# A change to a kernel

A Trainium2 kernel in raw Bass. Each change is traced through the code before it is run; then its result is given, and at the end why.

## The inputs

From the reference program:

~~~python
D_MODEL = 1024
BATCH = 1
SEQ = 512
DEPTH = 2
HEAD_DIM = 64
MLA_HEADS = 8
MLA_NOPE = 64
MLA_ROPE = 32
MLA_V = 64
MLA_Q_LORA = 384
MLA_KV_LORA = 256
ROPE_THETA = 10000.0
SWA_HEADS = 8
SWA_KV_HEADS = 2
SWA_WINDOW = 128
REL_BUCKETS = 32
REL_MAX_DIST = 128
FOX_HEADS = 16
D_FF = 4 * D_MODEL
D_PLE = 256
BLOCK_Q = 128
DN_ALPHA = (2 * DEPTH) ** 0.25
DN_BETA = (8 * DEPTH) ** -0.25
NORM_EPS = 1e-5
NEG_INF = -1e30
N_EVEN = (DEPTH + 1) // 2
N_ODD = DEPTH // 2
EVEN_SPLIT = (MLA_Q_LORA, MLA_KV_LORA, MLA_ROPE, SWA_HEADS * HEAD_DIM,
              SWA_KV_HEADS * HEAD_DIM, SWA_KV_HEADS * HEAD_DIM)
EVEN_IN = MLA_Q_LORA + MLA_KV_LORA + MLA_ROPE + (SWA_HEADS + 2 * SWA_KV_HEADS) * HEAD_DIM
EVEN_MIX = MLA_HEADS * MLA_V + SWA_HEADS * HEAD_DIM
ODD_SPLIT = (FOX_HEADS * HEAD_DIM, FOX_HEADS * HEAD_DIM, FOX_HEADS * HEAD_DIM, FOX_HEADS)
ODD_IN = 3 * FOX_HEADS * HEAD_DIM + FOX_HEADS
ODD_MIX = FOX_HEADS * HEAD_DIM
DEPTH_2 = 1
CHUNK = 64
N_BRANCH = 4
def setup_inputs(seed=0):
    out = dict(first_inputs(seed))
    for name, value in second_inputs(seed + 1).items():
        if name != "x":
            out[name + "_2"] = value
    return out
def setup_inputs(seed=0):
    import zlib
    import numpy as np
    out = dict(_drawn_inputs(seed))
    spreads = {}
    factors = {'ev_q_norm': 8.0,
     'ev_kv_norm': 8.0,
     'ev_sinks': 59.196,
     'ple_b_gate': 5.858,
     'norm_mem_2': 4.621,
     'rel_bias': 3.662,
     'hgrn_norm_2': 4.006,
     'pool_scale_2': 2.9}
    for name, (base, spread) in spreads.items():
        noise = np.random.default_rng([zlib.crc32(name.encode()), seed]).standard_normal(out[name].shape)
        drawn = base * np.exp(spread * noise) if base else spread * noise
        out[name] = __import__('jax').numpy.asarray(drawn.astype(out[name].dtype))
    for name, factor in factors.items():
        out[name] = (out[name] * factor).astype(out[name].dtype)
    return out
~~~

## The kernel

This version passes the check below. Parts that the changes do not touch are left out, as marked.

~~~python
import itertools
import math
from contextlib import ExitStack
import numpy as np
import concourse.bass as bass
from concourse import mybir
F32, F32R, BF16, I32 = mybir.dt.float32, mybir.dt.float32r, mybir.dt.bfloat16, mybir.dt.int32
ALU, ACT, AX = mybir.AluOpType, mybir.ActivationFunctionType, mybir.AxisListType
P = 128
T = 512
D = 1024
DT = D // P
# ... lines 13 to 63 left out
SEMS = """const_in x_in0 x_in1 x_in2 x_in3 x_cpa x_cpd small_in relb_in band_out band_in decay_out decay_in decay2_in y_out p_in xt ident x_hi x_lo zeroed misc
 misc_free sq kr rs_ln rs_exp rsq norm n_hi n_lo v_half scores score_free biased rowmax probs probs_n ptrans
 ptev pv o_hi o_lo sinkexp bandv sum7 sum8 mean cen sqr var ln_t x_new h_relu h_sq h_hi h_lo fl fox_c chain_d
# ... lines 67 to 69 left out
def program(nc, known, t):
    cnt = Counts(known)
    ctx = ExitStack()
    with ctx:
# ... lines 74 to 140 left out
        RTB = {"cq": [at(f"RTQ{c}", [P, T], F32, acc_at + 10240 + 2048 * c) for c in range(3)]}
        RTB["ckv"] = [at(f"RTK{c}", [P, T], F32, xh_at + 16384 + 8192 + 2048 * c) for c in range(3)]
# ... lines 143 to 368 left out
            return HEAD0[kind] // 2 + g
        def score_read(n):
            return "biased" if n // 8 in BIASED else "score_free"
        def exp_read(n):
            return "probs" if n // 8 in BIASED else "score_free"
        def pe_scores(pe, kind, g, qb):
            ns = [item(kind, 2 * g + e, qb) for e in range(2)]
            ks = keys(kind, qb)
            lo = (ks[0] - qb + 1) * P if kind == "swa" else 0
            w = len(ks) * P
            plain = kind in ("swa", "mem")
            xs = [None, None]
            for e in range(2):
                if ns[e] >= 2:
                    wait(pe, score_read(ns[e] - 2), ns[e] - 2)
            if kind == "fox" and qb == 0:
                evac_of(pe, M_FOX + 3 * g)
                evac_of(pe, M_FOX + 3 * g + 1)
            if kind == "swa" and qb == 0:
                evac_of(pe, M_A["q", g])
            if kind == "mla" and qb == 0:
                evac_of(pe, M_A["uq", 2 * g])
                evac_of(pe, M_A["uq", 2 * g + 1])
                evac_of(pe, M_A["ukv", 2 * g])
                evac_of(pe, M_A["ukv", 2 * g + 1])
                pe.wait_ge(sem["chain_p"], cnt.value("chain_p", "krope"))
            for e in range(2):
                q, k, _ = operands(kind, 2 * g + e)
                xs[e] = pe.matmul(PB[2 + e][:, lo:lo + w], q[:, qb * P:qb * P + P], k[:, ks[0] * P:ks[0] * P + w], start=True, stop=plain)
                if plain:
                    done(xs[e], "scores", ns[e])
            if not plain:
                for e in range(2):
                    if kind == "dsa":
                        x = pe.matmul(PB[2 + e][:, 0:w], ID16[:], MSK[:, qb, 0:w], start=False, stop=True)
                    else:
                        x = pe.matmul(PB[2 + e][:, w - P:w], ID16[:], CA16[:], start=False, stop=True)
                    done(x, "scores", ns[e])
        def pe_transposes(pe, kind, g, qb):
            ks = keys(kind, qb)
            for e in range(2):
                n = item(kind, 2 * g + e, qb)
                pe.wait_ge(sem["probs_n"], cnt.value("probs_n", n))
                if n >= 2:
                    pe.wait_ge(sem["ptev"], cnt.value("ptev", n - 2))
                for c, _ in enumerate(ks):
                    x = pe.transpose(PB[4 + e][:, c * P:c * P + P], PR[:, e, c * P:c * P + P], ID[:])
                done(x, "ptrans", n)
        def pe_values(pe, kind, g):
            gp = pair_of(kind, g)
            vs = [operands(kind, 2 * g + e)[2] for e in range(2)]
            pe.wait_ge(sem["ptev"], cnt.value("ptev", item(kind, 2 * g + 1, TT - 1)))
            if kind == "fox":
                pe.wait_ge(sem["misc_free"], cnt.value("misc_free", ("vp", g)))
            if kind == "swa" and g == 0:
                pe.wait_ge(sem["misc_free"], cnt.value("misc_free", "vs"))
            if kind == "mla":
                pe.wait_ge(sem["misc_free"], cnt.value("misc_free", ("v4", g)))
            if gp >= 1:
                pe.wait_ge(sem["o_lo"], cnt.value("o_lo", gp - 1))
            parts = pv_parts(kind)
            seen = set()
            for c, (j, q0, q1) in enumerate(parts):
                first = c == 0
                if kind == "swa":
                    first = q0 not in seen
                    seen.add(q0)
                    lastp = not any(p[1] == q0 for p in parts[c + 1:])
                else:
                    lastp = c == len(parts) - 1
                for e in range(2):
                    x = pe.matmul(PB[6][e * 64:e * 64 + 64, q0 * P:q1 * P], vs[e](j), PT[:, e, j, q0 * P:q1 * P], start=first, stop=lastp)
            done(x, "pv", gp)
        def nothing(c):
            pass
        def steps_of(kinds, n_pairs):
            return [(kind, g, qb) for kind in kinds for g in range(n_pairs) for qb in range(TT)]
        def pe_attend(pe, kinds, n_pairs, between=nothing, start=None):
            steps = steps_of(kinds, n_pairs)
            pe_scores(pe, *steps[0])
            if start:
                start()
            for c, (kind, g, qb) in enumerate(steps):
                if c + 1 < len(steps):
                    pe_scores(pe, *steps[c + 1])
                if qb == 0 and c:
                    pe_values(pe, *steps[c - 1][:2])
                pe_transposes(pe, kind, g, qb)
                between(c)
            pe_values(pe, *steps[-1][:2])
        def dve_max(dve, kind, g, qb):
            for e in range(2):
                h = 2 * g + e
                n = item(kind, h, qb)
                ks = keys(kind, qb)
                w = len(ks) * P
                st = STAT[:, 8 + 4 * (n % 4):12 + 4 * (n % 4)]
                if kind in ("swa", "fox"):
                    lo = (ks[0] - qb + 1) * P if kind == "swa" else 0
                    if n >= 2:
                        wait(dve, exp_read(n - 2), n - 2)
                    if kind == "swa" and qb == 0:
                        dve.tensor_copy(SW[:, e, 256:257], SINK[:, h:h + 1])
                    dve.wait_ge(sem["scores"], cnt.value("scores", n))
                    if kind == "fox" and qb == e == 0:
                        dve.wait_ge(sem["decay_in" if g % 2 == 0 else "decay2_in"], 32 * (g // 2 + 1))
                    bias = BIAS[:, h, lo:lo + w] if kind == "swa" else BC[:, g % 2, e, 0:w]
                    least = SINK[:, h:h + 1] if kind == "swa" else 3e38
                    done(dve.tensor_tensor_reduce(SW[:, e, lo:lo + w], PB[2 + e][:, lo:lo + w], bias, 1.0, least,
                                                  ALU.add, ALU.min, st[:, 1:2]), "biased", n)
                else:
                    dve.wait_ge(sem["scores"], cnt.value("scores", n))
                    if n >= 4:
                        dve.wait_ge(sem["probs_n"], cnt.value("probs_n", n - 4))
                    done(dve.tensor_reduce(st[:, 1:2], PB[2 + e][:, 0:w], AX.X, ALU.min), "rowmax", n)
        def act_exp(act, kind, g, qb, e):
            h = 2 * g + e
            n = item(kind, h, qb)
            ks = keys(kind, qb)
            w = len(ks) * P
            st = STAT[:, 8 + 4 * (n % 4):12 + 4 * (n % 4)]
            if n >= 2:
                act.wait_ge(sem["ptrans"], cnt.value("ptrans", n - 2))
            if kind in ("swa", "fox"):
                lo = (ks[0] - qb + 1) * P if kind == "swa" else 0
                hi = 257 if kind == "swa" else w
                act.wait_ge(sem["biased"], cnt.value("biased", n))
                done(act.activation(PR[:, e, 0:hi - lo], SW[:, e, lo:hi], ACT.Exp, bias=st[:, 1:2], scale=-1.0,
                                    accum_out=st[:, 2:3]), "probs", n)
            else:
                act.wait_ge(sem["rowmax"], cnt.value("rowmax", n))
                done(act.activation(PR[:, e, 0:w], PB[2 + e][:, 0:w], ACT.Exp, bias=st[:, 1:2],
                                    scale=-1.0, accum_out=st[:, 2:3]), "score_free", n)
        def dve_normalise(dve, kind, g, qb):
            for e in range(2):
                n = item(kind, 2 * g + e, qb)
                w = len(keys(kind, qb)) * P
                st = STAT[:, 8 + 4 * (n % 4):12 + 4 * (n % 4)]
                wait(dve, exp_read(n), n)
                done(dve.reciprocal(st[:, 0:1], st[:, 2:3]), "chain_d", ("rec", n))
                dve.wait_ge(sem["chain_d"], cnt.value("chain_d", ("rec", n)))
                done(dve.tensor_scalar(PR[:, e, 0:w], PR[:, e, 0:w], st[:, 0:1], None, ALU.mult), "probs_n", n)
        def act_copy_transposed(act, kind, g, qb, e):
            gp = pair_of(kind, g)
            n = item(kind, 2 * g + e, qb)
            ks = keys(kind, qb)
            if gp >= 1 and qb == 0:
                act.wait_ge(sem["pv"], cnt.value("pv", gp - 1))
            act.wait_ge(sem["ptrans"], cnt.value("ptrans", n))
            done(act.activation(PT[:, e, ks[0]:ks[0] + len(ks), qb * P:qb * P + P],
                                PB[4 + e][:, 0:len(ks) * P].rearrange("p (j q) -> p j q", q=P), ACT.Copy), "ptev", n)
        def out_parts(kind):
            if kind in ("dsa", "mem"):
                br = 2 if kind == "dsa" else 3
                return YHI[br], YLO[br]
            return {"swa": (OSH, OSL), "mla": (OMH, OML), "fox": (XH, XL)}[kind]
        def act_out(act, kind, pair):
            gp = pair_of(kind, pair)
            tile = pair
            act.wait_ge(sem["pv"], cnt.value("pv", gp))
            done(act.activation(out_parts(kind)[0][:, tile], PB[6][:], ACT.Copy), "o_hi", gp)
        def dve_out(dve, kind, pair):
            gp = pair_of(kind, pair)
            tile = pair
            dve.wait_ge(sem["o_hi"], cnt.value("o_hi", gp))
            oh, ol = out_parts(kind)
            done(dve.tensor_tensor(ol[:, tile], PB[6][:], oh[:, tile].bitcast(F32), ALU.subtract), "o_lo", gp)
        def act_attend(act, kinds, n_pairs, between=nothing, start=None):
            steps = steps_of(kinds, n_pairs)
            for e in range(2):
                act_exp(act, *steps[0], e)
            if start:
                start()
            for c, (kind, g, qb) in enumerate(steps):
                if qb == 0 and c:
                    act_out(act, *steps[c - 1][:2])
                for e in range(2):
                    act_copy_transposed(act, kind, g, qb, e)
                    if c + 1 < len(steps):
                        act_exp(act, *steps[c + 1], e)
                between(c)
            act_out(act, *steps[-1][:2])
        def dve_attend(dve, kinds, n_pairs, between=nothing, last=True, start=None):
            steps = steps_of(kinds, n_pairs)
            dve_max(dve, *steps[0])
            if start:
                start()
            dve_normalise(dve, *steps[0])
            for c, (kind, g, qb) in enumerate(steps):
                if c + 1 < len(steps):
                    dve_max(dve, *steps[c + 1])
                if qb == 0 and c:
                    dve_out(dve, *steps[c - 1][:2])
                if c + 1 < len(steps):
                    dve_normalise(dve, *steps[c + 1])
                between(c)
            if last:
                dve_out(dve, *steps[-1][:2])
# ... lines 567 to 584 left out
        def rsqrt_act(act, key, width, eps, n=T, bufs=None):
            r = (bufs or (RS, TMP, VT))[0]
            act.wait_ge(sem["misc"], cnt.value("misc", ("var", key)))
            done(act.activation(r[:, 0:n], PB[7][:, 0:n], ACT.Ln, bias=eps[:], scale=1.0 / width), "rs_ln", key)
            act.wait_ge(sem["rs_ln"], cnt.value("rs_ln", key))
            done(act.activation(r[:, 0:n], r[:, 0:n], ACT.Exp, scale=-0.5), "rs_exp", key)
        def rsqrt_dve(dve, key, width, eps, n=T, bufs=None):
            r, v, q = bufs or (RS, TMP, VT)
            dve.wait_ge(sem["rs_ln"], cnt.value("rs_ln", key))
            done(dve.tensor_scalar(v[:, 0:n], PB[7][:, 0:n], 1.0 / width, eps, ALU.mult, ALU.add), "misc_free", ("var", key))
            dve.wait_ge(sem["rs_exp"], cnt.value("rs_exp", key))
            done(dve.tensor_tensor(q[:, 0:n], r[:, 0:n], r[:, 0:n], ALU.mult), "chain_d", ("n1", key))
            dve.wait_ge(sem["misc_free"], cnt.value("misc_free", ("var", key)))
# ... lines 598 to 603 left out
        def square_of(act, key, j):
            evac_of(act, M_LN[key] + j)
            done(act.activation(X[:, j], ACC[:, j], ACT.Square), "sqr", (key, j))
        def residual_act(act, key, st, per_out):
            act.preload_act_table_set(LN_TABLE)
            if key == "ln1_0":
                for o in range(DT):
                    if o % 2 == 0:
                        hi_ahead(act, st)
                        st.n += 1
                    if o:
                        square_of(act, key, o - 1)
                square_of(act, key, DT - 1)
                st.m += DT
                return
            for c in range(DT * per_out):
                hi_ahead(act, st)
                st.n += 1
                if c and c % per_out == 0:
                    square_of(act, key, c // per_out - 1)
            square_of(act, key, DT - 1)
            st.m += DT
        def ln_act(act, key, b, st=None):
            act.wait_ge(sem["misc"], cnt.value("misc", ("mean", key)))
            done(act.activation(MEAN, PB[7][:], ACT.Copy, scale=-1.0 / D), "mn", key)
            act.wait_ge(sem["mn"], cnt.value("mn", key))
            done(act.activation(MEANSQ[key[:3]], MEAN, ACT.Square), "m2", key)
            act.wait_ge(sem["ln_v"], cnt.value("ln_v", key))
            done(act.activation(RS[:], TMP[:], ACT.Ln), "rs_ln", key)
            act.wait_ge(sem["rs_ln"], cnt.value("rs_ln", key))
            done(act.activation(RS[:], RS[:], ACT.Exp, scale=-0.5), "chain_a", ("rs", key))
            act.wait_ge(sem["chain_a"], cnt.value("chain_a", ("rs", key)))
            done(act.activation(PB[7][:], RS[:], ACT.Square), "rs_exp", key)
            if st:
                hi_ahead(act, st)
                st.n += 1
            for j in range(DT):
                act.wait_ge(sem["norm"], cnt.value("norm", (key, j)))
                done(act.activation(XH[:, j], ACC[:, j], ACT.Identity, bias=VEC[:, b + j:b + j + 1]), "x_hi", (key, j))
        def ln_pool(pool, key, b):
            sum2 = SUM2[key[:3]]
            if key[:3] == "ln1":
                l = int(key[-1])
                pool.wait_ge(sem["xt"], cnt.value("xt", ("p", l, 1)))
            for j in range(1, DT - 1):
                evac_of(pool, M_LN[key] + j)
                if j > 1:
                    pool.wait_ge(sem["sum7"], cnt.value("sum7", (key, j - 1)))
                done(pool.tensor_tensor(SUM1, SUM1 if j > 1 else ACC[:, 0], ACC[:, j], ALU.add), "sum7", (key, j))
                pool.wait_ge(sem["sqr"], cnt.value("sqr", (key, j)))
                if j > 1:
                    pool.wait_ge(sem["sum7q"], cnt.value("sum7q", (key, j - 1)))
                done(pool.tensor_tensor(sum2, sum2 if j > 1 else X[:, 0], X[:, j], ALU.add), "sum7q", (key, j))
            pool.wait_ge(sem["mn"], cnt.value("mn", key))
            for j in range(1, DT):
                done(pool.tensor_tensor(ACC[:, j], ACC[:, j], MEAN, ALU.add), "cen", (key, j))
            pool.wait_ge(sem["x_lo"], cnt.value("x_lo", (key, DT - 1)))
            for j in range(DT):
                done(pool.tensor_scalar(X[:, j], ACC[:, j], VEC[:, b + j:b + j + 1], None, ALU.add), "x_full", (key, j))
        def ln_dve(dve, key, g, b):
            dve.wait_ge(sem["mn"], cnt.value("mn", key))
            dve.scalar_tensor_tensor(ACC[:, 0], PB[7][:], -1.0 / D, ACC[:, 0], ALU.mult, ALU.add)
            dve.wait_ge(sem["varb"], cnt.value("varb", key))
            dve.wait_ge(sem["m2"], cnt.value("m2", key))
            done(dve.scalar_tensor_tensor(TMP[:], PB[6][:], 1.0 / D, MEANSQ[key[:3]], ALU.mult, ALU.subtract), "chain_d", ("v", key))
            dve.wait_ge(sem["chain_d"], cnt.value("chain_d", ("v", key)))
            done(dve.tensor_scalar(TMP[:], TMP[:], 0.0, 1e-5, ALU.max, ALU.add), "ln_v", key)
            dve.wait_ge(sem["ln_v"], cnt.value("ln_v", key))
            dve.wait_ge(sem["rs_exp"], cnt.value("rs_exp", key))
            done(dve.scalar_tensor_tensor(PB[7][:], PB[7][:], -0.5, TMP[:], ALU.mult, ALU.mult), "chain_d", ("n2", key))
            dve.wait_ge(sem["chain_d"], cnt.value("chain_d", ("n2", key)))
            done(dve.scalar_tensor_tensor(PB[6][:], PB[7][:], 1.5, RS[:], ALU.add, ALU.mult), "misc_free", ("mean", key))
            dve.wait_ge(sem["misc_free"], cnt.value("misc_free", ("mean", key)))
            for j in range(DT + 1):
                if j < DT:
                    if j:
                        dve.wait_ge(sem["cen"], cnt.value("cen", (key, j)))
                    done(dve.scalar_tensor_tensor(ACC[:, j], ACC[:, j], VEC[:, g + j:g + j + 1], PB[6][:], ALU.mult, ALU.mult), "norm", (key, j))
                if j:
                    dve.wait_ge(sem["norm"], cnt.value("norm", (key, j - 1)))
                    dve.wait_ge(sem["x_hi"], cnt.value("x_hi", (key, j - 1)))
                    done(dve.scalar_tensor_tensor(XL[:, j - 1], ACC[:, j - 1], VEC[:, b + j - 1:b + j], XH[:, j - 1].bitcast(F32), ALU.add, ALU.subtract), "x_lo", (key, j - 1))
        FIRST = [("k", 0), ("v", 0), ("q", 0), ("q", 1)]
        WITH_SWA = [("cq", 0), ("cq", 1), ("q", 2), ("cq", 2), ("ckv", 0), ("var", "cq"), ("ckv", 1), ("root1", "cq"), ("q", 3), ("root2", "cq"),
                    ("kr", 0), ("krot", 0), ("var", "ckv"), ("uq", 0), ("root1", "ckv"), ("uq", 1), ("root2", "ckv"), ("uq", 2), ("ukv", 0), ("ukv", 1),
                    ("uq", 3), ("rt", 0)]
        WITH_MLA = [("v4", 0), ("ukv", 2), ("ukv", 3), ("os", 0), ("v4", 1), ("os", 1)]
        WITH_MLA += [("uq", 4), ("uq", 5), ("ukv", 4), ("ukv", 5), ("uq", 6), ("uq", 7), ("v4", 2), ("ukv", 6), ("ukv", 7)]
        WITH_MLA += [("os", 2), ("os", 3), ("v4", 3), ("os", 4), ("os", 5), ("os", 6), ("os", 7)]
        PIECES = {"cq": 8, "ckv": 8, "q": 8, "kr": 8, "uq": 3, "ukv": 2, "os": 4, "krot": 0, "root1": 0, "root2": 0}
        QUOTA = [6, 6, 6, 6, 6, 6, 5, 5, 5, 5, 5, 5, 5, 4, 4, 4, 3, 4, 6, 2, 3, 4, 6, 2, 3, 4, 6, 2, 3, 4, 6, 2]
        ENDED = [[] for _ in QUOTA]
        c = total = 0
        for events, c_first in ((WITH_SWA, 0), (WITH_MLA, 16)):
            total = sum(QUOTA[:c_first])
            for ev in events:
                total += PIECES.get(ev[0], 1)
                ENDED[next(c for c in range(len(QUOTA)) if sum(QUOTA[:c + 1]) >= total)].append(ev)
            assert total == sum(QUOTA[:c_first + 16]), (total, sum(QUOTA[:c_first + 16]))
        IN_A = FIRST + [ev for ev in WITH_SWA + WITH_MLA if ev[0] in ("cq", "q", "ckv", "kr", "uq", "ukv", "os")]
        M_A = {ev: 2 + c for c, ev in enumerate(IN_A)}
        TILES_A = [ev for ev in IN_A if ev[0] != "os" or ev[1] % 2 == 0]
        BLOCKS_A = {c: {"uq": 3, "ukv": 2}.get(ev[0], 8) for c, ev in enumerate(TILES_A)}
        misc_keys = ["bandv", "vec", "vec2", "vs", *[("bandt", k) for k in range(4)]]
        misc_keys += [ev for ev in WITH_SWA + WITH_MLA if ev[0] in ("var", "rt", "v4")]
        ROPED = {}
        for c, ev in enumerate(TILES_A):
            if ev[0] in ("kr", "uq"):
                ROPED[c] = 32 + max([0] + [ROPED[n] for n in ROPED if n % 4 == c % 4])
        V_HELD = {M_A["ukv", i] + 2: i for i in range(8)}
        misc_keys += [
                     ("mean", "ln1_0"), ("mean", "ln2_0"),
                     *[("vp", j) for j in range(8)],
                     ("mean", "ln1_1"), ("mean", "ln2_1"), *[("memt", k) for k in range(4)],
                     ("var", "mixpre"), "mv", ("pw", 0), ("pw", 1), "iwt", "svt",
                     ("hv", 0), ("hv", 1), ("var", "hg0"), ("var", "hg1"), ("var", "mixpost"), "crossed", "rms_tok"]
        misc_order = {k: c for c, k in enumerate(misc_keys)}
        LAYERS = 2
        total_tiles = 12 + 16 + 8 + 64 + 10
        total_tiles += 1 + 24 + 8 + 64 + 10
        HALF_TILES = set()
        N_W1 = total_tiles + 4
        N_GATE = {3: N_W1 + 12, 1: N_W1 + 24, 2: N_W1 + 48, 0: N_W1 + 60}
        N_W2 = N_W1 + 36
        N_OUT2 = N_W1 + 72
        HALF_TILES |= {N_GATE[br] + 3 * i + 1 for br in (3, 1, 2) for i in range(4)}
        G_LAST = {o: N_GATE[0] + n for o, n in enumerate((0, 1, 2, 3, 4, 6, 8, 10))}
        B_LAST = {o: N_GATE[0] + n for o, n in enumerate((5, 5, 7, 7, 9, 9, 11, 11))}
        HALF_TILES |= set(B_LAST.values())
        total_tiles = N_OUT2 + 8 + sum(2 * n + 16 for n in HID)
        BRANCHES = (3, 1, 2, 0)
        SLOT = (0, 4, 7, 9)
        M_MQ = 0
        M_IN = 2
        M_OUT = M_IN + 12 + 16 + 16 + 48 + 8
        M_OUT += 1 + 24 + 8 + 48 + 8
        M_MQ = M_OUT + 2
        M_GATE = {3: M_MQ + 12, 1: M_MQ + 28, 2: M_MQ + 56, 0: M_MQ + 72}
        def gate_bank(br, o):
            return M_GATE[br] + (o if br == 0 else 2 * o)
        def branch_bank(br, o):
            return M_GATE[br] + 2 * o + 1
        def gate_tile(br, o):
            return G_LAST[o] if br == 0 else N_GATE[br] + 3 * (o // 2) + 2 * (o % 2)
        def bank_ready(eng, m):
            if m >= 2:
                eng.wait_ge(evac[m % 2], m // 2)
        M_FOX = M_IN + 101
        M_LN = {"ln1_0": M_IN + 36, "ln2_0": M_IN + 84, "ln1_1": M_IN + 125, "ln2_1": M_IN + 173}
        MEM_TURNED = {1: (0, 1), 2: (2, 3)}
        PLE_TILES = ((4, 5, 6, 7), *range(DT))
        LAST_BEFORE = {0: [item("mla", 6 + e, TT - 1) for e in range(2)], 1: [item("fox", 14 + e, TT - 1) for e in range(2)]}
        def proj_wait(eng, l, o, n0):
            if o < 4:
                eng.wait_ge(sem["kept"], cnt.value("kept", (l, o)))
            elif o == 7:
                eng.wait_ge(used[n0 % 4], n0 // 4 + 1)
            else:
                eng.wait_ge(sem["pj"], cnt.value("pj", (l, o)))
        def wview(name, l=0):
            return t[name][l].rearrange("(k p) n -> p k n", p=P)
        n_small = 16 * (3 + len(vec_src) + len(vec2_src))
        HP = 2
        block = ctx.enter_context(nc.Block())
        @block.sync
        def _(sp):
            st = Stream()
            def load(src, nk, m, k=0, i=0, per=0):
                s, u = st.slot(k, i, per)
# ... lines 773 to 857 left out
            col = {"cq": 0, "ckv": 384, "q": 672, "k": 1184, "v": 1312}
            def load_a(what, i):
                if what == "uq":
                    load_turned(WQ[:, :, i, 64:96], 3, 96)
                    loadn(WQ[:, :, i], 3, 96)
                elif what == "ukv":
                    loadn(WK[:, :, i * P:i * P + P], 2, P)
                elif what == "kr":
# ... lines 866 to 956 left out
        def _(pool):
# ... lines 958 to 963 left out
            pool.wait_ge(sem["kr"], cnt.value("kr", "twice"))
# ... lines 965 to 1020 left out
        def _(pe):
# ... lines 1022 to 1073 left out
            def sum_squares(key, src, n, width=T, ones=None):
# ... lines 1075 to 1079 left out
                pe_misc(pe, ("var", key), go)
# ... lines 1081 to 1119 left out
            def second_pe():
# ... lines 1121 to 1136 left out
                pe_misc(pe, ("var", "mixpre"), x_squares)
# ... lines 1138 to 1308 left out
                for pr in range(2):
# ... lines 1310 to 1312 left out
                    pe_misc(pe, ("var", f"hg{pr}"), go)
# ... lines 1314 to 1339 left out
                pe_misc(pe, ("var", "mixpost"), squares_out)
# ... lines 1341 to 1448 left out
            def fill(events):
                for what, i in events:
                    if what in ("krot", "root1", "root2"):
                        continue
                    if what not in ("var", "rt", "v4") and st.m in V_HELD:
                        pe.wait_ge(sem["v_half"], cnt.value("v_half", V_HELD[st.m]))
                    if what in ("cq", "ckv", "q"):
                        yield from lin_parts(pe, st, [8], XH, XL)
                    elif what == "kr":
                        yield from lin_parts(pe, st, [8], XH, XL, 64)
                    elif what == "uq":
                        if i == 0:
                            for j in range(3):
                                evac_of(pe, M_A["cq", j])
                        yield from lin_parts(pe, st, [3], CQH, CQL)
                    elif what == "ukv":
                        if i == 0:
                            for j in range(2):
                                evac_of(pe, M_A["ckv", j])
# ... lines 1468 to 1472 left out
                    elif what == "var":
                        def go():
                            js = range(3) if i == "cq" else range(3, 5)
# ... lines 1476 to 1479 left out
                        pe_misc(pe, ("var", i), go)
                    elif what == "rt":
                        pe.wait_ge(sem["rsq"], cnt.value("rsq", "ckv"))
                        turn(("rt", 0), RK, 4)
# ... lines 1484 to 1486 left out
                    if what in ("cq", "ckv", "q", "kr", "uq", "ukv"):
# ... lines 1488 to 1490 left out
            pieces = itertools.chain(fill(WITH_SWA), fill(WITH_MLA))
# ... lines 1492 to 1587 left out
        def _(act):
# ... lines 1589 to 1618 left out
            def event(what, i):
                if what in ("k", "uq"):
                    skip()
                elif what == "kr":
# ... lines 1623 to 1630 left out
                elif what in ("cq", "ckv"):
                    step()
                    b, ub = st.bank(0)
                    j = i if what == "cq" else 3 + i
# ... lines 1635 to 1638 left out
                elif what == "ukv":
# ... lines 1640 to 1647 left out
                elif what == "var":
                    if i == "cq":
                        act.wait_ge(sem["zeroed"], cnt.value("zeroed", "eps"))
                    rsqrt_act(act, i, 384 if i == "cq" else 256, EPS5, bufs=RTB[i])
# ... lines 1652 to 1738 left out
                act.wait_ge(sem["rs_ln"], cnt.value("rs_ln", "mem"))
# ... lines 1740 to 1925 left out
                act.wait_ge(sem["rs_ln"], cnt.value("rs_ln", "ffnpre"))
# ... lines 1927 to 1986 left out
                act.wait_ge(sem["rs_ln"], cnt.value("rs_ln", "ffnpost"))
# ... lines 1988 to 2035 left out
        def _(dve):
# ... lines 2037 to 2082 left out
            def event(what, i):
# ... lines 2084 to 2086 left out
                elif what in ("cq", "ckv"):
                    lo_ahead(dve, st)
                    j = i if what == "cq" else 3 + i
# ... lines 2090 to 2103 left out
                elif what == "kr":
                    skip()
                elif what == "krot":
                    evac_of(dve, M_A["kr", 0])
                    done(dve.tensor_tensor(KR[64:128, :], KR[64:128, :], TURN[64:128, :], ALU.mult), "kr", "parts")
                    dve.wait_ge(sem["kr"], cnt.value("kr", "parts"))
                    done(dve.tensor_copy(RTB["cq"][1][64:96, :], KR[96:128, :]), "kr", "moved")
                    dve.wait_ge(sem["kr"], cnt.value("kr", "moved"))
                    done(dve.tensor_tensor(KR[64:96, :], KR[64:96, :], RTB["cq"][1][64:96, :], ALU.add), "kr", "rot")
                    dve.wait_ge(sem["kr"], cnt.value("kr", "rot"))
                    done(dve.tensor_copy(KR[96:128, :], KR[64:96, :]), "kr", "twice")
                elif what == "uq":
# ... lines 2116 to 2118 left out
                elif what == "ukv":
# ... lines 2120 to 2122 left out
                elif what == "rt":
                    dve.wait_ge(sem["misc"], cnt.value("misc", ("rt", 0)))
                    done(dve.tensor_copy(RT, PB[7][:].rearrange("p (j n) -> p j n", n=P)[:, :, 0]), "misc_free", ("rt", 0))
                elif what == "v4":
                    dve.wait_ge(sem["misc"], cnt.value("misc", ("v4", i)))
                    dve.wait_ge(sem["misc_free"], cnt.value("misc_free", ("rt", 0)))
                    turned = PB[7][:].rearrange("p (j n) -> p j n", n=P)
                    done(dve.tensor_tensor(V4[:, :, i * P:i * P + P], turned, RT.unsqueeze(2).to_broadcast([P, TT, P]), ALU.mult), "misc_free", ("v4", i))
                elif what == "root1":
                    r, v, q = RTB[i]
                    dve.wait_ge(sem["rs_ln"], cnt.value("rs_ln", i))
                    done(dve.tensor_scalar(v[:], PB[7][:], 1.0 / (384 if i == "cq" else 256), 1e-5, ALU.mult, ALU.add), "misc_free", ("var", i))
                    dve.wait_ge(sem["rs_exp"], cnt.value("rs_exp", i))
                    done(dve.tensor_tensor(q[:], r[:], r[:], ALU.mult), "chain_d", ("n1", i))
                    dve.wait_ge(sem["misc_free"], cnt.value("misc_free", ("var", i)))
                    dve.wait_ge(sem["chain_d"], cnt.value("chain_d", ("n1", i)))
                    done(dve.scalar_tensor_tensor(q[:], q[:], -0.5, v[:], ALU.mult, ALU.mult), "chain_d", ("n2", i))
                elif what == "root2":
                    r, v, q = RTB[i]
                    dve.wait_ge(sem["chain_d"], cnt.value("chain_d", ("n2", i)))
                    done(dve.scalar_tensor_tensor(r[:] if i == "cq" else RK[:], q[:], 1.5, r[:], ALU.add, ALU.mult), "rsq", i)
                    dve.wait_ge(sem["rsq"], cnt.value("rsq", i))
                    if i == "cq":
# ... lines 2146 to 2308 left out
                dve.wait_ge(sem["rs_ln"], cnt.value("rs_ln", "mem"))
                link(dve.tensor_scalar(MRB[1][:], PB[6][:, 0:NMEM], 1.0 / D, 1e-6, ALU.mult, ALU.add))
                dve.wait_ge(sem["rs_exp"], cnt.value("rs_exp", "mem"))
# ... lines 2312 to 2646 left out
                dve.wait_ge(sem["rs_exp"], cnt.value("rs_exp", "ffnpre"))
# ... lines 2648 to 2702 left out
                dve.wait_ge(sem["rs_ln"], cnt.value("rs_ln", "ffnpost"))
                link(dve.tensor_scalar(STAT[:, 12:16], PB[7][:, 0:4], 1.0 / D, 1e-6, ALU.mult, ALU.add))
                dve.wait_ge(sem["rs_exp"], cnt.value("rs_exp", "ffnpost"))
# ... lines 2706 to 2781 left out
~~~

## The check

Each version is built for the chip and then run in the instruction-level simulator with its race detector on. The run must end, and the outputs must be finite and agree with the reference within bounds. A version can fail by a data race, a semaphore race, a deadlock, NaN or inf, wrong values, a read of memory that it has not written, or a refusal by the build. The simulator fills memory that was never written with NaN and refuses most reads of bytes that still belong to an earlier tile.

## Change 1, to the kernel above

~~~diff
--- before.py
+++ after.py
@@ -684,9 +684,9 @@
                     dve.wait_ge(sem["x_hi"], cnt.value("x_hi", (key, j - 1)))
                     done(dve.scalar_tensor_tensor(XL[:, j - 1], ACC[:, j - 1], VEC[:, b + j - 1:b + j], XH[:, j - 1].bitcast(F32), ALU.add, ALU.subtract), "x_lo", (key, j - 1))
         FIRST = [("k", 0), ("v", 0), ("q", 0), ("q", 1)]
-        WITH_SWA = [("cq", 0), ("cq", 1), ("q", 2), ("cq", 2), ("ckv", 0), ("var", "cq"), ("ckv", 1), ("root1", "cq"), ("q", 3), ("root2", "cq"),
-                    ("kr", 0), ("krot", 0), ("var", "ckv"), ("uq", 0), ("root1", "ckv"), ("uq", 1), ("root2", "ckv"), ("uq", 2), ("ukv", 0), ("ukv", 1),
-                    ("uq", 3), ("rt", 0)]
+        WITH_SWA = [("cq", 0), ("cq", 1), ("cq", 2), ("ckv", 0), ("var", "cq"), ("q", 2), ("root1", "cq"), ("ckv", 1), ("root2", "cq"), ("uq", 0),
+                    ("q", 3), ("uq", 1), ("var", "ckv"), ("kr", 0), ("krot", 0), ("root1", "ckv"), ("uq", 2), ("root2", "ckv"), ("uq", 3),
+                    ("ukv", 0), ("ukv", 1), ("rt", 0)]
         WITH_MLA = [("v4", 0), ("ukv", 2), ("ukv", 3), ("os", 0), ("v4", 1), ("os", 1)]
         WITH_MLA += [("uq", 4), ("uq", 5), ("ukv", 4), ("ukv", 5), ("uq", 6), ("uq", 7), ("v4", 2), ("ukv", 6), ("ukv", 7)]
         WITH_MLA += [("os", 2), ("os", 3), ("v4", 3), ("os", 4), ("os", 5), ("os", 6), ("os", 7)]
~~~

### Trace

1. There is one hunk: `WITH_SWA` is reordered.
   - `q 2` moves behind `var cq`.
   - `ckv 1` moves behind `root1 cq`.
   - `uq 0`, `q 3`, `uq 1` and `var ckv` now come before `kr 0` and `krot 0`.
   - `uq 3` now comes before the two `ukv`.
   - Derived tables that change: `IN_A`, `M_A`, `TILES_A`, `BLOCKS_A`, `ROPED`, `V_HELD`, `ENDED`.
   - Buffers concerned: `XH`, `XL`, `RTB`, `KR`, PB[7], and the two banks behind `evac`.

2. Does the piece count still fit? cq 24, ckv 16, q 16, kr 8, uq 12, ukv 4, var 2 and rt 1 make 83. The first 16 quotas give 36 + 35 + 12 = 83. The assert holds.

3. Bank numbers from `M_A`, starting at 2 after the four of `FIRST`: cq 6, 7, 8; ckv0 9; q2 10; ckv1 11; uq0 12; q3 13; uq1 14; kr 15; uq2 16; uq3 17; ukv0 18; ukv1 19. Steps from `ENDED`, with running quotas 6, 12, 18, 24, 30, 36, 41, 46, 51, 56, 61, 66, 71, 75, 79, 83: q2 ends at total 41, step 6; root2 cq at 49, step 8; uq0 at 52, step 9; q3 at 60, step 10; var ckv at 64, step 11; kr at 72, step 13; rt at 83, step 15.

4. Do q2 and q3 arrive in time for SWA? `pe_scores` for pair 2 (step 8) is issued in loop trip 7, after q2 at step 6. Pair 3 (step 12) is issued in trip 11, after q3 at step 10. `evac_of(pe, M_A["q", g])` therefore waits for work already issued.

5. Does uq0 run before its inputs exist? On PE it waits `evac_of(pe, M_A["cq", j])` for 6, 7 and 8, all earlier. On DVE its event (step 9) follows `root2 cq` (step 8). The order cq, root, uq is kept.

6. Is the PB[7] order disturbed? `misc_keys` filters var cq, var ckv, rt, v4 in the same relative order. `root1 cq` frees var cq at step 6, well before var ckv. Nothing is lost here.

7. `V_HELD` now has keys 20 and 21 for the first two ukv, which are ukv 2 and ukv 3 of `WITH_MLA`. Both are still tested by `st.m in V_HELD`. The evacuation lines for ukv are left out, but the keys follow `M_A`.

8. `krot` uses `RTB["cq"][1][64:96, :]` as scratch. It still follows `root2 cq` on DVE, whose wait on `("n2", i)` covers the last printed read of v.

9. Where does `RTB["ckv"]` lie? It is `at(f"RTK{c}", [P, T], F32, xh_at + 16384 + 8192 + 2048 * c)`. `XH` holds 8 tiles of 512 four-byte values, so 8 * 2048 = 16384 bytes per partition from `xh_at`. The address begins 8192 bytes past the end of XH, which is four tiles into the next 16384-byte block. The allocation of `XL` is left out, but the form of the offset fits XL directly after XH, making RTK0, RTK1 and RTK2 the bytes of XL tiles 4, 5 and 6.

10. Who still reads XL? `lin_parts(pe, st, [8], XH, XL, 64)` for kr, and cq, ckv and q likewise. In the old order kr was the last of these and `var ckv` came behind it, so its square sums on PE followed every read of XL. In the new order PE issues var ckv at total 64 and then kr's eight pieces, totals 65 to 72.

11. Is there an ordering between the two? ACT's event runs `rsqrt_act(..., bufs=RTB[i])`: it waits `("var", "ckv")` on `misc` and then writes `r[:, 0:n]` with Ln, and Exp again, where r is RTK0. That wait covers PE only through the var matmuls. The kr matmuls come later on PE, and bank 15 needs only bank 13 (q3) evacuated, a step-10 event. No printed wait puts ACT's write after kr's read of XL tile 4, or kr's read after the write. The Trainium skill says that engines run in parallel and synchronise only through semaphores, so queue order gives no cover.

12. Do RTK1 and RTK2 race too? DVE writes them in `root1 ckv`, which follows `krot`, and that begins with `evac_of(dve, M_A["kr", 0])`. Those writes land after kr's matmuls. Only ACT's write of RTK0 is exposed.

13. Weighing: counts, banks and PB[7] hold. The fault is ACT overwriting XL tile 4 with the ckv root while PE still has kr to multiply from it. It could also make kr's values wrong, but the unordered pair exists on any schedule and the race detector meets it first. The forecast is a data race; the one unprinted link is XL's base address, which the offset arithmetic and the old order both support.

Verdict before the run: it fails with a data race (chance of passing: 8 in 100).

### Result

The version failed with a data race.

~~~text
RaceCondition: Single-core race (core 0)
READ(XL_54) without proper synchronization with prior op WRITE(RTK0_93) which is Activation instruction #101, but this READ is only synchronized with Activation instructions through #98.
Prior Instruction I-10666 : ACT Activation wait:S[rs_ln]>=2 out=[dt.float32@RTK0_93_set:[[512, 128], [1, 512]]] in=[dt.float32@RTK0_93_set:[[512, 128], [1, 512]], 0, -0.5, 0] func=ActivationFunctionType.Exp  update:S[rs_exp]++1
Current Instruction I-2162 :  PE Matmult out=[dt.float32@PB1_set:[[512, 64], [1, 512]]] in=[dt.float32r@XL_54_set+2048:[[4096, 128], [1, 512]], dt.float32r@WH_50_set+1536:[[4096, 128], [1, 64]]] start_tensor_calc=False stop_tensor_calc=False tile_size=(128, 64) tile_position=(0, 0) 
~~~

## Trying a fix

Steps 10 and 11 found this: `RTK0_93` is the ckv root buffer, its Exp is ACT's I-10666, and PE's I-2162 reads `XL_54` at tile 4 for kr. The repair must put kr's matmuls before `("var", "ckv")`, whose `misc` count ACT already awaits.

~~~diff
--- before.py
+++ after.py
@@ -686,5 +686,5 @@
         FIRST = [("k", 0), ("v", 0), ("q", 0), ("q", 1)]
         WITH_SWA = [("cq", 0), ("cq", 1), ("cq", 2), ("ckv", 0), ("var", "cq"), ("q", 2), ("root1", "cq"), ("ckv", 1), ("root2", "cq"), ("uq", 0),
-                    ("q", 3), ("uq", 1), ("var", "ckv"), ("kr", 0), ("krot", 0), ("root1", "ckv"), ("uq", 2), ("root2", "ckv"), ("uq", 3),
+                    ("q", 3), ("uq", 1), ("kr", 0), ("krot", 0), ("var", "ckv"), ("root1", "ckv"), ("uq", 2), ("root2", "ckv"), ("uq", 3),
                     ("ukv", 0), ("ukv", 1), ("rt", 0)]
         WITH_MLA = [("v4", 0), ("ukv", 2), ("ukv", 3), ("os", 0), ("v4", 1), ("os", 1)]
~~~

All XL readers among the fills now precede var ckv on PE, so ACT's existing wait covers them. The total stays 83 and every bank number stays the same, since var has none. Now kr ends at 71, step 12, and var ckv at 72, step 13, with root1 ckv. The remaining risk is left-out rotary work of uq 0 and uq 1, which still precedes `krot`: a wait on `kr` there could deadlock, or shared scratch could race. Chance of passing: 73 in 100.

The patched version deadlocked.

~~~text
DeadlockException: Deadlock detected!
simulate(): machine quiescent with 6 timeline(s) still parked — deadlock:
  Core 0: ACT waits for PE, PE waits for ACT.
  The program has branches, so an instruction said to be still to come may never run.
  Core 0: ACT is stuck at I-10713 (Activation, kernel.py:518): ptrans (Sem138) is 30 and must be >= 31. PE I-2240 (Matmult, kernel.py:415) would add 1, but comes 7 instructions after I-2232, where PE is stuck; 129 more instructions would add to it.
  Core 0: PE is stuck at I-2232 (EventSemaphore, just before kernel.py:397): evac0 (Sem238) is 9 and must be >= 10. ACT I-11332 (Activation, kernel.py:1707) would add 1, but comes 327 instructions after I-10713, where ACT is stuck; 103 more instructions would add to it.
[cut]
~~~

### A second try, on top of the first

The XL race no longer shows; the deadlock behind it comes from the change's placing of `uq 3` ahead of both `ukv`. In trip 15 PE issues `pe_scores` of the first MLA step before step 15's transposes. There it waits for `M_A["ukv", 0]`, bank 18, which likely is `evac0` 10. ACT at I-10713 waits for those transposes, `ptrans` 31. `ukv 0` ends at total 80 and `ukv 1` at 82, both past 79, so their ACT and DVE events fall in step 15: ACT's come after that copy, and DVE's after a `dve_max` that needs the same scores. The message is cut before the other stuck timelines. Both `ukv` must end by total 79, step 14; only `uq 3` has to move back, since its pair starts at step 20. `uq 0` and `uq 1` end sooner already.

~~~diff
--- before.py
+++ after.py
@@ -686,6 +686,6 @@
         FIRST = [("k", 0), ("v", 0), ("q", 0), ("q", 1)]
         WITH_SWA = [("cq", 0), ("cq", 1), ("cq", 2), ("ckv", 0), ("var", "cq"), ("q", 2), ("root1", "cq"), ("ckv", 1), ("root2", "cq"), ("uq", 0),
-                    ("q", 3), ("uq", 1), ("kr", 0), ("krot", 0), ("var", "ckv"), ("root1", "ckv"), ("uq", 2), ("root2", "ckv"), ("uq", 3),
-                    ("ukv", 0), ("ukv", 1), ("rt", 0)]
+                    ("q", 3), ("uq", 1), ("kr", 0), ("krot", 0), ("var", "ckv"), ("root1", "ckv"), ("uq", 2), ("root2", "ckv"),
+                    ("ukv", 0), ("ukv", 1), ("uq", 3), ("rt", 0)]
         WITH_MLA = [("v4", 0), ("ukv", 2), ("ukv", 3), ("os", 0), ("v4", 1), ("os", 1)]
         WITH_MLA += [("uq", 4), ("uq", 5), ("ukv", 4), ("ukv", 5), ("uq", 6), ("uq", 7), ("v4", 2), ("ukv", 6), ("ukv", 7)]
~~~

With uq 2 at total 75, the two ukv end at 77 and 79, step 14, so their evacuations precede the wait in trip 15. `uq 3` ends at 82 and `rt` at 83. Banks 16 to 19 then carry uq 2, ukv 0, ukv 1, uq 3, as in the passing kernel, and `V_HELD` follows. What remains is a race in left-out rotary work of uq 0 and uq 1 before `krot`; getting as far as the MLA wait speaks against it. Chance of passing: 86 in 100.

The patched version passed the check.

The runs confirm that the XL race is gone, and that the deadlock goes once both `ukv` end by step 14; the patched version was not run on a chip. The patch cures both faults. It gives up `var ckv` ahead of kr and `uq 3` ahead of `ukv`. Putting `uq 2` in place of `uq 3` behind both `ukv` could mend the deadlock too: `uq 3` would end at total 75 and the two `ukv` at 77 and 79. That `evac0` 10 is bank 18 rested partly on left-out lines.

## Why change 1 failed

Every read of an XL tile must be ordered against the ACT write into the scratch that shares its bytes; this follows from the code's layout and the race message. Before the change, kr ended at total 65 and `("var", "ckv")` at 66. ACT's `misc` wait covered kr as well, since the Trainium skill states that matmuls start and complete in program order.

The second rule follows from the order inside a trip. What the first MLA `pe_scores` waits for must be evacuated by `between(14)`, because the scores of step 16 are issued in trip 15 ahead of `between(15)`. Before the change, the two `ukv` ended at totals 77 and 79, in step 14.

A chip would be harmed: its engines run in parallel and are ordered only by semaphores, so kr could multiply root values in place of XL.

The trace in hindsight. Steps 9 to 11 decided the race: the address overlap, kr moved behind `var ckv`, and no wait joining the two. Step 13's "counts, banks and PB[7] hold" was too broad, because step 4 checked only SWA; the same check on MLA pair 0 would have found the deadlock, which the first run did not reach because the race came first. The run of the first try bears it out. Step 9 guessed XL's base from the offset's form, and the race message settles that guess for tile 4. Step 11's "No printed wait" rested partly on left-out PE lines, and the message closes it too. The reported write is the Exp, the second of the two writes named there. Steps 7 and 12 lean on left-out evacuation lines, and no run tests their claims separately. The totals 64 and 72 and bank 15 recount correctly. The rotary risk that both forecasts named in left-out lines did not show in the patched version.

To carry over. When a work list shared by several engines is reordered, find scratch buffers placed by address inside another buffer, and check that the event whose semaphore releases the scratch write still follows the last read of the aliased tiles, or that another wait orders the two. Then check, for every phase that waits on the list, that each awaited entry still ends in a step before the one in which the wait is issued.
